# A change to a kernel

A Trainium2 kernel in raw Bass. Each change is traced through the code before it is run; then its result is given, and at the end why.

## The inputs

From the reference program:

~~~python
D_MODEL = 1024
BATCH = 1
SEQ = 256
DEPTH = 2
MEM_LEN = 256
MLA_HEADS = 8
MLA_NOPE_DIM = 64
MLA_ROPE_DIM = 32
MLA_V_DIM = 64
Q_LORA_RANK = 384
KV_LORA_RANK = 256
ROPE_THETA = 10000.0
DIL_HEADS = 8
DIL_HEAD_DIM = 64
DIL_PATTERNS = ((128, 1), (512, 4), (2048, 16))
N_BUCKETS = 32
MAX_DISTANCE = 2048
X_HEADS = 4
X_HEAD_DIM = D_MODEL // X_HEADS
D_FF = 4 * D_MODEL
Q_BLOCK = 128
EPS = 1e-6
MLA_WIDTH = MLA_HEADS * MLA_V_DIM
DIL_WIDTH = DIL_HEADS * DIL_HEAD_DIM
MIX_WIDTH = MLA_WIDTH + DIL_WIDTH
MLA_QK_DIM = MLA_NOPE_DIM + MLA_ROPE_DIM
IN_WIDTH = Q_LORA_RANK + KV_LORA_RANK + MLA_ROPE_DIM + 3 * DIL_WIDTH
DEPTH_2 = 1
D_MIX = D_MODEL
HEAD_DIM = 64
SG_WIDTH = D_MIX // 2
SG_GROUPS = SG_WIDTH // HEAD_DIM
SG_CHUNK = 128
NSA_WIDTH = D_MIX - SG_WIDTH
NSA_HEADS = NSA_WIDTH // HEAD_DIM
NSA_KV_HEADS = 2
NSA_GROUP = NSA_HEADS // NSA_KV_HEADS
KV_WIDTH = NSA_KV_HEADS * HEAD_DIM
N_BRANCH = 3
CMP_BLOCK = 32
CMP_STRIDE = 16
CMP_HIDDEN = 256
SLC_BLOCK = 64
def setup_inputs(seed=0):
    out = dict(first_inputs(seed))
    for name, value in second_inputs(seed + 1).items():
        if name != "x":
            out[name + "_2"] = value
    return out
def setup_inputs(seed=0):
    import zlib
    import numpy as np
    out = dict(_drawn_inputs(seed))
    spreads = {}
    factors = {'norm_mix_g_2': 2.695,
     'sg_ln_g_2': 8.0,
     'sg_ln_b_2': 8.0,
     'sg_b_2': 2.82,
     'q_norm_g_2': 8.0,
     'k_norm_g_2': 8.0,
     'cmp_b1_2': 8.0,
     'cmp_b2_2': 8.0,
     'mix_out_g_2': 3.217,
     'norm_mem_g_2': 8.0,
     'mem_kv_norm_g_2': 8.0,
     'mem_q_norm_g_2': 8.0,
     'mem_k_norm_g_2': 8.0,
     'norm_ffn_g_2': 7.173}
    for name, (base, spread) in spreads.items():
        noise = np.random.default_rng([zlib.crc32(name.encode()), seed]).standard_normal(out[name].shape)
        drawn = base * np.exp(spread * noise) if base else spread * noise
        out[name] = __import__('jax').numpy.asarray(drawn.astype(out[name].dtype))
    for name, factor in factors.items():
        out[name] = (out[name] * factor).astype(out[name].dtype)
    return out
~~~

## The kernel

This version passes the check below. Parts that the changes do not touch are left out, as marked.

~~~python
from contextlib import ExitStack
import numpy as np
import concourse.bass as bass
from concourse import mybir
F32 = mybir.dt.float32
F32R = mybir.dt.float32r
I32 = mybir.dt.int32
ALU = mybir.AluOpType
ACT = mybir.ActivationFunctionType
AX = mybir.AxisListType
P = 128
T = 256
TI = T // P
D = 1024
KD = D // P
EPS = 1e-6
DEPTH = 2
SLAB = 8 * 256
RAW = 2
RING = 3
P_RING, PT_RING = 4, 2
N_BANKS = 8
NEG = -1.0e30
Q_RANK, KV_RANK, ROPE = 384, 256, 32
HEADS = 8
# ... lines 26 to 33 left out
C_IDENT, C_SEL, C_BLOCK, C_CAUSAL = 0, 128, 256, 384
# ... lines 35 to 38 left out
C_END = 1228
def shape_constants():
# ... lines 41 to 80 left out
PER = {
# ... lines 82 to 84 left out
    "slab_hi": 64, "act_hi": 32, "eps_sq": 3, "square": 24, "sq_half": 2, "root": 7, "c_square": 1, "c_hi": 5, "kpe": 1,
    "v_evac": 6, "probs": 16, "pt_a": 8, "xkv_evac": 8, "o_hi": 8, "a_evac": 12, "h_sq": 16,
    "slab_lo": 64, "act_lo": 32, "rstd": 4, "back_inv": 3, "x_back": 8, "both_roots": 1, "gains": 1, "g_next": 1, "rope_k": 1, "c_fold": 2, "sum_fold": 6, "z_evac": 20, "c_norm": 2,
# ... lines 88 to 90 left out
CREDIT = ["slab_lo", "root", "a_evac", "up_scaled", "x_new"]
TE_ORDER = (
# ... lines 93 to 96 left out
    + [("scores", u) for u in range(7, 10)] + [("ot", 0), ("ot", 1), ("slab", 13), ("slab", 14),
     ("turn", 6), ("scores", 10), ("turn", 7), ("slab", 15), ("pv", 6), ("pv", 7), ("scores", 11), ("turn", 8),
     ("turn", 9), ("slab", 16), ("pv", 8), ("pv", 9), ("turn", 10), ("turn", 11), ("slab", 17), ("pv", 10),
     ("pv", 11), ("slab", 18), ("ot", 2), ("ot", 3), ("half", 19), ("half", 20), ("rest", 19), ("rest", 20), ("slab", 21),
     ("slab", 22), ("values", 23), ("stat", 2), ("values_rest", 23), ("pair", 24), ("stat", 3), ("slab", 26),
     ("scores", 12), ("scores", 13), ("slab", 27), ("turn", 12), ("turn", 13), ("scores", 14), ("scores", 15),
     ("pv", 12), ("pv", 13), ("turn", 14), ("turn", 15),
     ("half", 28), ("pv", 14), ("pv", 15), ("half", 29), ("rest", 28), ("rest", 29), ("slab", 30), ("slab", 31),
# ... lines 105 to 111 stand in the diff
          ("slab", 25): ("mo0", 2)}
TE_ORDER_2 = (
    [("pair", 0), ("stat", 0), ("slab", 2), ("slab", 3), ("slab", 4), ("hs", 0), ("hs", 1), ("sgw", 0), ("sgw", 1),
# ... lines 115 to 119 left out
     ("turn", 7)] + [("mem", b) for b in range(4)] + [("cturn", 0), ("slab", 14), ("pv", 6), ("pv", 7), ("scores", 10),
     ("cpv", 0), ("cpv", 1), ("slab", 15), ("scores", 11), ("turn", 8), ("turn", 9), ("slab", 16), ("hs", 4), ("pv", 8),
     ("pv", 9), ("turn", 10), ("turn", 11), ("sgu", 0), ("sgu", 1), ("hb", 4), ("hs", 5), ("slab", 17), ("pv", 10),
     ("pv", 11), ("hb", 5), ("ot", 0), ("ot", 1), ("slab", 18), ("half", 19), ("ot", 2), ("ot", 3), ("half", 20),
# ... lines 124 to 213 left out
    for first, name, signal, done in ((12, "xk", "xkv_evac", 1), (16, "xv", "xkv_evac", 5), (19, "mix", "a_evac", 1),
                                      (24, "xq", "z_evac", 17), (28, "xo", "a_evac", 5)):
# ... lines 216 to 259 left out
def gain_rows_2(A):
    def rows(name):
        return A[name + "_2"][0].rearrange("(r c) -> r c", c=P)
    return [
        (N_MIX, rows("norm_mix_g")), (N_MEM, rows("norm_mem_g")), (N_KV, rows("mem_kv_norm_g")),
        (N_FFN, rows("norm_ffn_g")), (N_B1, A["cmp_b1_2"][0].rearrange("a (r c) -> (a r) c", c=P)),
        (N_MQ, rows("mem_q_norm_g")), (N_MK, rows("mem_k_norm_g")), (N_SGB, A["sg_b_2"][0]),
        (N_Q, A["q_norm_g_2"]), (N_K, A["k_norm_g_2"][0]), (N_B2, A["cmp_b2_2"][0]),
        (N_POS, A["cmp_pos_2"][0].rearrange("a (r e) c -> (a r) (e c)", e=2)),
    ]
def build(nc, A, out):
    ctx = ExitStack()
    with ctx:
        def sem(name):
            return ctx.enter_context(nc.semaphore(name))
        def sb(name, shape, dt=F32, on=ctx):
            return on.enter_context(nc.sbuf_tensor(name, shape, dt))
        raw = sb("raw", [P, RAW, SLAB])
        w_hi = sb("w_hi", [P, RING, SLAB], F32R)
        w_lo = sb("w_lo", [P, RING, SLAB], F32R)
        x_t = sb("x_t", [P, KD, T])
        neg_max = sb("neg_max", [P, 48])
        act_hi = sb("act_hi", [P, KD, T], F32R)
        act_lo = sb("act_lo", [P, KD, T], F32R)
        mem_t = sb("mem_t", [P, KD, T])
        cst = sb("cst", [P, C_END])
# ... lines 286 to 290 left out
        g_pre = sb("g_pre", [P, DEPTH + 1, 8])
# ... lines 292 to 306 left out
        with early:
            q_t = sb("q_t", [P, HEADS, T], on=early)
            k_t = sb("k_t", [P, HEADS, T], on=early)
            v_mla = sb("v_mla", [P, TI, 512], on=early)
# ... lines 311 to 319 left out
        banks = [ctx.enter_context(nc.psum_tensor(f"bank{b}", [P, 512], F32)) for b in range(N_BANKS)]
        toep_rows = nc.dram_tensor("toep_rows", [HEADS, 512], F32, kind="Internal").ap()
        toep_skew = nc.dram_tensor("toep_skew", [HEADS, P, 512], F32, kind="Internal").ap()
        sig = {name: sem(name) for name in PER}
        raw_loaded = [sem(f"raw_loaded{r}") for r in range(RAW)]
# ... lines 325 to 330 stand in the diff
        i_stat = sem("i_stat")
        i_inv = sem("i_inv")
        i_scaled = sem("i_scaled")
        i_step = sem("i_step")
        i_arg = sem("i_arg")
        i_sin = sem("i_sin")
        i_tables = sem("i_tables")
        out_stored = sem("out_stored")
        once = {name: sem("b2_" + name) for name in ONCE}
        def value(name, layer, n):
            return layer * PER[name] + (n + (PER[name] if name in CREDIT else 0))
        ident = cst[:, C_IDENT:C_IDENT + P]
        sel = cst[:, C_SEL:C_SEL + P]
        ones = sb("ones", [P, P])
        causal = cst[:, C_CAUSAL:C_CAUSAL + T]
        eps = cst[:, C_COL + 4:C_COL + 5]
        def twice(ap):
            return ap.unsqueeze(1).broadcast_to([ap.shape[0], 2, T])
        def halves(bank):
            return bank.rearrange("p (a t) -> p a t", a=2)
        def slab_source(l, s):
            def cols(name, a, b, r0=0, r1=D):
                return A[name][l, r0:r1, a:b].rearrange("(k p) n -> p k n", p=P)
            w_in = [(0, 256), (256, 512), (672, 928), (512, 672), (928, 1184), (1184, 1440),
                    (1440, 1696), (1696, 1952), (1952, 2208)]
            if s < 9:
                return cols("w_in", *w_in[s])
            if s < 11:
                return cols("w_uq", 384 * (s - 9), 384 * (s - 8), 0, Q_RANK)
            if s == 11:
                return cols("w_ukv", 0, 1024, 0, KV_RANK)
            if s == 23:
                return cols("w_xv", 768, 1024)
            for first, name in ((12, "w_xk"), (16, "w_xv"), (19, "w_mix_out"), (24, "w_xq"), (28, "w_xo")):
                if s < first + 4 - (name == "w_xv"):
                    return cols(name, 256 * (s - first), 256 * (s - first + 1))
            if s < 48:
                return cols("w_up", 256 * (s - 32), 256 * (s - 31))
            b, c = divmod(s - 48, 4)
            return cols("w_down", 256 * b, 256 * b + 256, D * c, D * (c + 1))
# ... lines 371 to 379 left out
        def slab_source_2(s):
# ... lines 381 to 387 left out
            if s < 9:
                kind, half = divmod(s - 5, 2)
# ... lines 390 to 431 left out
            r = src[:, 0:ra * rb].rearrange("p (a b) -> p a b", a=ra)
            return [(d[:, :, x0:x1], r[:, :, y0:y1]) for (x0, x1), (y0, y1) in pieces]
        def slot(layer, s):
# ... lines 435 to 441 stand in the diff
            views = pieces(s if s < 64 else 0, w_hi[:, slot(layer, s)], raw[:, s % RAW])
            for n, (d, r) in enumerate(views):
                ins = act.activation(d, r, ACT.Copy)
            ins.then_inc(sig["slab_hi"], 1)
        def split_lo(dve, layer, s):
            dve.wait_ge(sig["slab_hi"], value("slab_hi", layer, s + 1))
            sp = s if s < 64 else 0
            pieces = split_views_2 if second(layer) else split_views
            for (d, r), (h, _) in zip(pieces(sp, w_lo[:, slot(layer, s)], raw[:, s % RAW]),
# ... lines 451 to 456 stand in the diff
        USES_2 = bank_uses_2()
        INDEX_2 = {u[0]: n for n, u in enumerate(USES_2)}
# ... lines 459 to 462 left out
        def bank(use, layer=0):
            return banks[(INDEX_2 if second(layer) else INDEX)[use] % N_BANKS]
# ... lines 465 to 478 left out
        def products3(pe, o, stat_hi, stat_lo, mov_hi, mov_lo, first, last):
            pe.matmul(o, stat_hi, mov_hi, start=first, stop=False)
            pe.matmul(o, stat_hi, mov_lo, start=False, stop=False)
            return pe.matmul(o, stat_lo, mov_hi, start=False, stop=last)
        def w_view(layer, s, cols):
            return (w_hi[:, slot(layer, s)].rearrange("p (k n) -> p k n", n=cols),
                    w_lo[:, slot(layer, s)].rearrange("p (k n) -> p k n", n=cols))
        def columns_slab(pe, layer, s, o, src_hi, src_lo, ready=None, first=True, last=True):
            pe.wait_ge(sig["slab_lo"], value("slab_lo", layer, s + 1))
            wh, wl = w_view(layer, s, 256)
            for m in range(2):
                c = slice(128 * m, 128 * m + 128)
                for k in range(8):
                    if ready is not None and m == 0:
                        ready(k)
                    ins = products3(pe, o[:, T * m:T * m + T], wh[:, k, c], wl[:, k, c],
                                    src_hi[:, k], src_lo[:, k], first and k == 0, last and k == 7)
# ... lines 496 to 504 stand in the diff
                    wh, wl = w_view(layer, s + n, 256)
                    if second(layer) and s + n == 1:
                        tiles.append((o[:, 0:T], wh[:, k, 0:P], wl[:, k, 0:P], act_hi[:, k], act_lo[:, k], True))
                        for i in range(TI):
                            t = slice(P * i, P * i + P)
                            tiles.append((o[:, T + P * i:T + P * i + P], act_hi[:, k, t], act_lo[:, k, t],
                                          wh[:, k, P:2 * P], wl[:, k, P:2 * P], False))
                    else:
                        for m in range(2):
                            tiles.append((o[:, T * m:T * m + T], wh[:, k, P * m:P * m + P], wl[:, k, P * m:P * m + P],
                                          act_hi[:, k], act_lo[:, k], m == 0))
                for dst, stat_hi, stat_lo, mov_hi, mov_lo, opens in tiles:
                    pe.matmul(dst, stat_hi, mov_hi, start=k == 0 and opens, stop=False, skip_group_check=True)
                    if mov_hi.shape[-1] == T:
# ... lines 519 to 522 left out
                for dst, stat_hi, stat_lo, mov_hi, mov_lo, opens in tiles:
                    if mov_hi.shape[-1] == T:
# ... lines 525 to 528 left out
        def half_slab(pe, layer, s, o, src_hi, src_lo, half, opens):
            pe.wait_ge(sig["slab_lo"], value("slab_lo", layer, s + 1))
# ... lines 531 to 541 left out
        def rows_slab(pe, layer, s, o, src_hi, src_lo):
            pe.wait_ge(sig["slab_lo"], value("slab_lo", layer, s + 1))
# ... lines 544 to 550 left out
        def unit(u):
            if u < 2:
                return 0, range(u, HEADS, 2), 1
            first = 4 * (u % 2) + u // 4
# ... lines 555 to 591 left out
        kc = flat(qk_dil)[:, 1792:1856].rearrange("p (v n) -> p v n", v=2)
        kc_raw = flat(qk_dil)[:, 1856:1886]
        gate_rows = sq_next[0:24, 0:T]
# ... lines 595 to 600 stand in the diff
        @block.sync
# ... lines 602 to 622 stand in the diff
                n = int(np.prod(src.shape[1:]))
                dst = raw[:, s % RAW, 0:n]
                if s in (3, 4):
                    dst = dst.rearrange("p (k v n) -> p k v n", k=8, v=2)
                    for v in range(2):
                        sp.dma_start(dst[:, :, v], src[:, :, v]).then_inc(raw_loaded[s % RAW], 16)
                else:
                    sp.dma_start(dst.rearrange("p (k n) -> p k n", k=src.shape[1]), src)\
                        .then_inc(raw_loaded[s % RAW], 16)
            for b in range(4):
                sp.wait_ge(once["out_evac"], b + 1)
                sp.dma_start(out[0, :, 256 * b:256 * b + 256].rearrange("(i p) n -> p i n", p=P), out_rows[:, b])\
                    .then_inc(out_stored, 16)
            sp.wait_ge(out_stored, 16 * 4)
        @block.gpsimd
        def _(pool):
# ... lines 639 to 643 left out
            def add_new_squares(layer, norm):
                for j in range(2):
                    pool.wait_ge(sig["square"], value("square", layer, 4 * norm + 2 * j + 2))
                    first, second_ = (qk_dil[:, 4 * j + 2 * n:4 * j + 2 * n + 2, :] for n in range(2))
                    pool.tensor_tensor(first, first, second_, ALU.add).then_inc(sig["sumsq"], 1)
            pool.memset(v_mla[:, 0, 0:2 * P], 0.0).then_inc(i_clear, 1)
# ... lines 650 to 661 stand in the diff
                              ("pre_mlp_g", G_PRE_MLP), ("post_mlp_g", G_POST_MLP),
                              ("q_norm_g", G_Q), ("kv_norm_g", G_KV)):
                n = A[name].shape[1] // P
                pool.dma_start(v_mla[row:row + n, 0, 0:2 * P].rearrange("r (l c) -> r l c", l=DEPTH),
                               A[name].rearrange("l (r c) -> r l c", c=P)).then_inc(i_load["gains"], 16)
            add_squares(0, 0)
            pool.wait_ge(i_evac, 6)
            pool.dma_start(toep_rows, qk_dil[0:HEADS, 0:2, :].rearrange("h a b -> h (a b)"))\
                .then_inc(i_load["rows"], 16)
            pool.wait_ge(i_load["rows"], 16)
            pool.dma_start(toep_skew, bass.AP(toep_rows.tensor, 0, [[512, HEADS], [0, P], [1, 512]]))\
                .then_inc(i_load["skew"], 16)
            pool.wait_ge(i_load["skew"], 16)
            pool.dma_start(toep[:, :, :], bass.AP(toep_skew.tensor, P - 1, [[511, P], [P * 512, HEADS], [1, T]]))\
                .then_inc(i_load["toep"], 16)
# ... lines 677 to 686 left out
            pool.dma_start(sg_w, A["sg_w_2"][0].rearrange("g t s -> t g s")).then_inc(once["sgw_loaded"], 16)
            pool.wait_ge(sig["slab_used"], value("slab_used", DEPTH - 1, 64))
            pool.dma_start(mem_rows_2, A["mem_2"][0].rearrange("(i p) n -> p i n", p=P))\
                .then_inc(once["mem_loaded"], 16)
            pool.wait_ge(once["cin"], 1)
            pool.dma_start(out_gain, bass.AP(A["mix_out_g_2"].tensor, 0, [[0, P], [512, 2], [1, 512]]))\
# ... lines 693 to 703 left out
                pool.tensor_tensor(b_tok[:, n % TI], b_tok[:, n % TI], o_tok[:, n % TI, :], ALU.add)\
                    .then_inc(once["b_sum"], 1)
            add_squares(DEPTH, 1)
# ... lines 707 to 721 stand in the diff
                        src_ready(k)
                    name = "act_hi" if n == 8 else "c_hi"
                    act.activation(dst[:, k], src[:, k], ACT.Copy, scale=gains[:, gain + k:gain + k + 1])\
                        .then_inc(sig[name], 1)
                    if square is not None and k % 2:
                        if gains is g_cur or gains is g_next:
                            act.activation(qk_dil[:, k - 1:k + 1, :], src[:, k - 1:k + 1], ACT.Square)\
                                .then_inc(sig["square"], 1)
                        else:
                            squares(layer, square, k // 2, src[:, k - 1:k + 1])
                    if square in (2, 4, 6) and (gains is g_cur or gains is g_next) and k == 2:
                        act.activation(eps_tile, branch_root, ACT.Square, scale=(8 * EPS) ** 0.5)\
                            .then_inc(sig["eps_sq"], 1)
# ... lines 735 to 753 left out
            def branch_out(layer, norm, first_slab, first, per_bank=1):
                name = {2: "mix", 4: "xo", 6: "down"}[norm]
                pos = {2: 1, 4: 3, 6: 5}[norm]
                for b in range(4):
# ... lines 758 to 760 left out
                    if b == 3 and norm > 2:
# ... lines 762 to 767 left out
                        act.activation(qk_dil[:, 7, :], bank(f"{name}3b")[:, T:2 * T], ACT.Copy).then_inc(sig["a_evac"], 1)
# ... lines 769 to 795 left out
            def turned_out(layer, u):
# ... lines 797 to 799 left out
                act.activation(p_t[:, u % PT_RING, :], bank(f"turn{u}", layer)[:, :], ACT.Copy)\
                    .then_inc(sig["pt_a"], 1)
            def o_part(layer, b, tile0, i):
                act.wait_ge(sig["o_turned"], value("o_turned", layer, b + 1))
                act.activation(o_hi[:, tile0:tile0 + 4, P * i:P * i + P],
                               bank(f"ot{b}", layer)[:, :].rearrange("p (a t) -> p a t", a=4), ACT.Copy)\
                    .then_inc(sig["o_hi"], 1)
            def head_part(layer, b, tile0, used):
# ... lines 808 to 816 stand in the diff
            for i in range(TI):
                act.activation(kx_t[:, 4 * i:4 * i + 4, :], prologue_mem[:, i, :].rearrange("p (a b) -> p a b", a=4),
                               ACT.Square, accum_out=row_sum[:, i:i + 1]).then_inc(i_stat, 1)
            act.wait_ge(i_load["cst"], 16)
# ... lines 821 to 823 left out
            squares(0, 0, 2, x_t[:, 4:6])
            split_hi(act, 0, 2)
            squares(0, 0, 3, x_t[:, 6:8])
            act.wait_ge(i_arg, 1)
            act.activation(rope[:, :], rope_k[:, :], ACT.Sin).then_inc(i_sin, 1)
            act.wait_ge(i_evac, 8)
            for layer in range(DEPTH):
                act.wait_ge(sig["gains"], value("gains", layer, 1))
                split_hi(act, layer, 3)
                (x_root_of if layer else root_of)(layer, 0, "stat0", T + TI)
                if layer == 0:
                    for b in range(4):
                        act.wait_ge(i_turned, 9 + b)
                        act.activation(mem_t[:, 2 * b:2 * b + 2, :], halves(banks[4 + b][:, :]), ACT.Copy)\
# ... lines 838 to 854 left out
                act.activation(k_t[64:P, :, :], bank("kpe")[64:P, 0:T].unsqueeze(1).broadcast_to([64, HEADS, T]),
                               ACT.Copy).then_inc(sig["kpe"], 1)
                split_hi(act, layer, 9)
                def values_out(b):
                    act.wait_ge(sig["slab_used"], value("slab_used", layer, 8 + b))
                    for t in range(TI):
                        act.activation(v_dil[:, t, T * b:T * b + T], bank(f"z{7 + b}")[:, T * t:T * t + T],
                                       ACT.Copy, scale=rstd[:, T + t:T + t + 1]).then_inc(sig["v_evac"], 1)
# ... lines 863 to 881 left out
                for t in range(TI):
# ... lines 883 to 886 left out
                    act.activation(v_mla[:, t, :], bank(f"uv{t}")[:, :], ACT.Copy).then_inc(sig["v_evac"], 1)
# ... lines 888 to 929 left out
                act.activation(vx[:, :, 3 * T:4 * T], halves(bank("xv3")[:, :]), ACT.Copy).then_inc(sig["xkv_evac"], 1)
# ... lines 931 to 949 left out
                scaled_hi(layer, 24, x_t, act_hi, G_PRE_MLP, square=4,
                          src_ready=lambda k: act.wait_ge(sig["x_new"], value("x_new", layer, 8 + k + 1)))
# ... lines 952 to 959 left out
                scaled_hi(layer, 32, x_t, act_hi, 0, square=6, gains=g_next,
                          src_ready=lambda k: act.wait_ge(sig["x_new"], value("x_new", layer, 16 + k + 1)))
# ... lines 962 to 974 left out
            def hidden_tanh(kind):
# ... lines 976 to 979 left out
                act.activation(ch_hi[:, c], ch_z[:, c], ACT.Copy, scale=0.5).then_inc(once["ch_hi"], 1)
# ... lines 981 to 1019 left out
            act.activation(cin_hi, cin, ACT.Copy).then_inc(once["cin_hi"], 1)
# ... lines 1021 to 1026 left out
            for n in range(2):
                act.wait_ge(once["sgw_turned"], n + 1)
                act.activation(sg_w[:, 4 * n:4 * n + 4], bank(f"sgw{n}", DEPTH)[:, :].rearrange(
                    "p (g t) -> p g t", g=4), ACT.Copy).then_inc(once["sgw_evac"], 1)
# ... lines 1031 to 1043 left out
            act.activation(gate_rows, bank("gates", DEPTH)[0:24, 0:T], ACT.Copy).then_inc(once["gate_rows"], 1)
# ... lines 1045 to 1088 left out
            for k in range(8):
                act.wait_ge(once["mem_turned"], k // 2 + 1)
                act.activation(act_hi[:, k], bank(f"mem{k // 2}", DEPTH)[:, T * (k % 2):T * (k % 2) + T], ACT.Copy,
                               scale=g_2[:, N_KV + k:N_KV + k + 1]).then_inc(sig["act_hi"], 1)
# ... lines 1093 to 1148 left out
            scaled_hi(DEPTH, 16, x_t, act_hi, N_MEM, square=1, gains=g_2,
                      src_ready=updated(0, [[22, 23], [24], [], []]))
# ... lines 1151 to 1164 left out
            scaled_hi(DEPTH, 24, x_t, act_hi, N_FFN, square=2, gains=g_2,
                      src_ready=updated(4, [[], [28], [], []]))
# ... lines 1167 to 1171 left out
            def rows_out(b):
                act.wait_ge(once["out_turned"], b + 1)
                act.activation(out_rows[:, b], halves(bank(f"out{b}", DEPTH)[:, :]), ACT.Copy)\
# ... lines 1175 to 1182 left out
        def _(dve):
            step = [0]
            def chained(ins):
                step[0] += 1
# ... lines 1187 to 1193 stand in the diff
                dve.tensor_copy(x_t[:, 2 * b:2 * b + 2, :], halves(banks[b][:, :])).then_inc(i_evac, 1)
            def inverse_root(layer, stat, dst, src):
                n = nth(stat) if second(layer) else {0: 1, 1: 2, 3: 3, 5: 4}[stat]
# ... lines 1197 to 1199 left out
            def rest(layer, name, n, src, gain, hi, lo, gains=g_cur):
                hi_name = "act_hi" if name == "act_lo" else "c_hi"
                k = (n - 1) % 8
                dve.wait_ge(sig[hi_name], value(hi_name, layer, n))
                dve.scalar_tensor_tensor(lo[:, k], src[:, k], gains[:, gain + k:gain + k + 1],
                                         hi[:, k].bitcast(F32), ALU.mult, ALU.subtract).then_inc(sig[name], 1)
# ... lines 1206 to 1253 left out
            def head_rest(layer, b, tile0):
                dve.wait_ge(sig["o_hi"], value("o_hi", layer, b + 1))
                dve.tensor_tensor(o_lo[:, tile0:tile0 + 2, :], halves(bank(f"o{b}", layer)[:, :]),
                                  o_hi[:, tile0:tile0 + 2, :].bitcast(F32), ALU.subtract).then_inc(sig["o_lo"], 1)
# ... lines 1258 to 1263 left out
            def residual(layer, stat, norm, a_first, gain, next_first, next_gain, next_gains=g_cur):
                factor = branch_root if norm or layer == 0 else down_inverse
                def times_root(k):
                    dve.tensor_tensor(x_t[:, k], x_t[:, k], factor, ALU.mult).then_inc(sig["x_part"], 1)
# ... lines 1268 to 1276 left out
                for k in range(8):
# ... lines 1278 to 1280 left out
                    dve.scalar_tensor_tensor(x_t[:, k], qk_dil[:, k], g_cur[:, gain + k:gain + k + 1],
                                             x_t[:, k], ALU.mult, ALU.add).then_inc(sig["x_new"], 1)
# ... lines 1283 to 1305 left out
            def rescaled(layer, norm):
                dve.wait_ge(sig["square"], value("square", layer, 8 * norm + 12))
                for j in range(4):
                    pair = x_t[:, 2 * j:2 * j + 2, :]
                    dve.tensor_tensor(pair, pair, twice(back_scale), ALU.mult).then_inc(sig["x_back"], 1)
                dve.wait_ge(sig["x_back"], value("x_back", layer, 4 * norm + 4))
            def hidden_up(layer, used, split):
                for b in range(17):
# ... lines 1314 to 1320 left out
                        split_lo(dve, layer, split + b)
                    if b:
                        dve.wait_ge(sig["h_sq"], value("h_sq", layer, b))
# ... lines 1324 to 1331 stand in the diff
            rows = banks[4][:, 0:2 * P].rearrange("p (l g) -> p l g", l=DEPTH)
            dve.tensor_copy(g_all[:, :, :], rows[:, :, 0:G_PITCH]).then_inc(i_evac, 1)
# ... lines 1334 to 1341 stand in the diff
            for i in range(TI):
                dve.tensor_scalar(prologue_mem[:, i, :], prologue_mem[:, i, :], row_inv[:, i:i + 1], None, ALU.mult)\
                    .then_inc(i_scaled, 1)
            split_lo(dve, 0, 2)
            dve.wait_ge(i_load["cst"], 16)
            dve.wait_ge(i_load["pos"], 16)
            col = cst[:, C_COL:C_COL + 8]
# ... lines 1349 to 1354 left out
            chained(dve.tensor_scalar(turns[:, :], turns[:, :], magic, None, ALU.subtract))
# ... lines 1356 to 1369 left out
            dve.wait_ge(i_evac, 8)
            for layer in range(DEPTH):
                dve.tensor_copy(g_cur[:, :], g_all[:, layer, :]).then_inc(sig["gains"], 1)
                dve.wait_ge(sig["gains"], value("gains", layer, 1))
# ... lines 1374 to 1379 left out
                dve.wait_ge(i_load["rows"], 16)
# ... lines 1381 to 1407 left out
                dve.wait_ge(i_load["toep"], 16)
# ... lines 1409 to 1527 left out
                dve.tensor_copy(g_next[:, :], g_pre[:, layer + 1, :]).then_inc(sig["g_next"], 1)
# ... lines 1529 to 1661 left out
            dve.tensor_tensor(cin_lo, cin, cin_hi.bitcast(F32), ALU.subtract).then_inc(once["cin_lo"], 1)
# ... lines 1663 to 1761 left out
            for k in range(8):
                dve.wait_ge(sig["act_hi"], v2("act_hi", 10 + k - k % 2))
                dve.scalar_tensor_tensor(act_lo[:, k], bank(f"mem{k // 2}", DEPTH)[:, T * (k % 2):T * (k % 2) + T],
                                         g_2[:, N_KV + k:N_KV + k + 1], act_hi[:, k].bitcast(F32),
                                         ALU.mult, ALU.subtract).then_inc(sig["act_lo"], 1)
# ... lines 1767 to 1875 left out
        def _(pe):
            def turn_rows(rows, first_bank):
                for b in range(4):
                    for k in range(2):
                        for i in range(TI):
                            ins = pe.transpose(banks[first_bank + b][:, T * k + P * i:T * k + P * i + P],
                                               rows[:, i, P * (2 * b + k):P * (2 * b + k) + P], ident)
                    ins.then_inc(i_turned, 1)
# ... lines 1884 to 1898 stand in the diff
            ins.then_inc(i_turned, 1)
            pe.wait_ge(i_load["gains_2"], 16 * len(gain_rows_2(A)))
            pe.transpose(banks[7][:, 0:P], v_mla[:, 1, 0:P], ident).then_inc(i_turned, 1)
# ... lines 1902 to 1909 stand in the diff
                    pe.matmul(b[:, 0:T], ident, cst[:, 0:T], start=True, stop=True)
            def weights_first(layer, s, use, n):
                b = open_bank(pe, layer, use)
                pe.wait_ge(sig["slab_lo"], value("slab_lo", layer, s + 1))
                w = w_hi[:, slot(layer, s)]
# ... lines 1915 to 1920 left out
            def last_slab(layer, s, outs, src_hi, src_lo, opens, n):
                pe.wait_ge(sig["slab_lo"], value("slab_lo", layer, s + 1))
                wh, wl = w_view(layer, s, 256)
                for m, o in enumerate(outs):
                    c = slice(P * m, P * m + P)
# ... lines 1926 to 2046 left out
            def slab(layer, s):
                names = [u for u, _, _ in slab_banks(s)]
                if s in (9, 10):
                    wh, wl = w_view(layer, s, 512)
                    pe.wait_ge(sig["slab_lo"], value("slab_lo", layer, s + 1))
# ... lines 2052 to 2063 left out
                elif s == 11:
                    pe.wait_ge(sig["slab_lo"], value("slab_lo", layer, s + 1))
# ... lines 2066 to 2090 left out
                elif s < 48:
# ... lines 2092 to 2097 left out
                    columns_slab(pe, layer, s, b, *((o_hi, o_lo) if from_o else (act_hi, act_lo)), ready=wait)
# ... lines 2099 to 2110 left out
            def down_slab(layer, s, outs, c, apart):
                pe.wait_ge(sig["slab_lo"], value("slab_lo", layer, s + 1))
# ... lines 2113 to 2134 left out
            def half(layer, s):
# ... lines 2136 to 2142 left out
            def values_of(layer, s, o, tiles):
                wh, wl = w_view(layer, s, 256)
                for k in tiles:
                    for i in range(TI):
                        t = slice(P * i, P * i + P)
                        dst = o[:, T * i:T * i + T]
                        pe.matmul(dst, act_hi[:, k, t], wh[:, k], start=k == 0 and i == 0, stop=False, skip_group_check=True)
                        pe.matmul(dst, act_hi[:, k, t], wl[:, k], start=False, stop=False, skip_group_check=True)
                        ins = pe.matmul(dst, act_lo[:, k, t], wh[:, k], start=False, stop=k == 7, skip_group_check=True)
                return ins
            def values(layer, s):
                o = open_bank(pe, layer, slab_banks(s)[0][0])
                pe.wait_ge(sig["slab_lo"], value("slab_lo", layer, s + 1))
# ... lines 2156 to 2158 left out
            steps = {"values": values, "values_rest": values_rest, "half": half, "rest": rest_of, "slab": slab, "pair": pair, "stat": stat, "kpe": kpe, "scores": scores, "turn": turn, "pv": pv, "ot": turn_o}
            for layer in range(DEPTH):
                for kind, n in TE_ORDER:
# ... lines 2162 to 2167 stand in the diff
                        pe.wait_ge(i_mem_evac, 4)
                    if (kind, n) == ("slab", 34):
                        weights_first(layer, 34, "up2", 6)
                    if (kind, n) == ("half", 19):
# ... lines 2172 to 2179 left out
            def head_sums(n):
                b = open_bank(pe, DEPTH, f"hs{n}")
                pe.wait_ge(once["hs_square"], n + 1)
                if n == 3:
                    pe.matmul(b[:, 0:30], cst[:, C_BLOCK:C_BLOCK + P], head_sq[:, n % 2, 0:30], start=True, stop=True)\
                        .then_inc(once["hs_mm"], 1)
                    return
                over = cst[:, C_BLOCK:C_BLOCK + P:64] if n < 4 else ones[:, 0:1]
# ... lines 2188 to 2338 left out
            def slab_2(s):
                names = [u for u, _, _ in slab_banks_2(s)]
                act_parts, o_parts = (act_hi, act_lo), (o_hi, o_lo)
                if s == 2:
                    b = open_bank(pe, DEPTH, names[0])
                    pe.wait_ge(sig["slab_lo"], v2("slab_lo", s + 1))
# ... lines 2345 to 2354 left out
                elif 5 <= s < 9:
                    kind, half = divmod(s - 5, 2)
                    b = open_bank(pe, DEPTH, names[0]) if half == 0 else bank(f"ch{kind}", DEPTH)
                    pe.wait_ge(sig["slab_lo"], v2("slab_lo", s + 1))
# ... lines 2359 to 2365 left out
                elif s == 10:
                    b = open_bank(pe, DEPTH, names[0])
                    pe.wait_ge(sig["slab_lo"], v2("slab_lo", s + 1))
# ... lines 2369 to 2377 left out
                elif s == 9:
                    b = open_bank(pe, DEPTH, names[0])
                    pe.wait_ge(sig["slab_lo"], v2("slab_lo", s + 1))
# ... lines 2381 to 2387 left out
                elif s in (25, 26):
                    wh, wl = w_view(DEPTH, s, 512)
                    pe.wait_ge(sig["slab_lo"], v2("slab_lo", s + 1))
# ... lines 2391 to 2428 left out
def kernel(**inputs):
# ... lines 2430 to 2433 left out
    arrays, A = {}, {}
    for name, a in inputs.items():
        a = np.ascontiguousarray(a)
        arrays[f"in_{name}_dram"] = a
        A[name] = nc.dram_tensor(f"in_{name}_dram", a.shape, mybir.dt.from_np(a.dtype), kind="ExternalInput").ap()
# ... lines 2439 to 2442 left out
~~~

## The check

Each version is built for the chip and then run in the instruction-level simulator with its race detector on. The run must end, and the outputs must be finite and agree with the reference within bounds. A version can fail by a data race, a semaphore race, a deadlock, NaN or inf, wrong values, a read of memory that it has not written, or a refusal by the build. The simulator fills memory that was never written with NaN and refuses most reads of bytes that still belong to an earlier tile.

## Change 1, to the kernel above

~~~diff
--- before.py
+++ after.py
@@ -105,7 +105,7 @@
      ("stat", 4), ("pair", 32), ("stat", 5)]
     + [("slab", s) for s in range(34, 64)] + [("stat", 6)])
 FIRST_VALUES = 4
-FIRST_CONSTANTS = 7
+FIRST_CONSTANTS = 12
 WARM = {("pair", 0): ("z0", 4),
         ("pair", 32): ("up0", 3), }
 WARM_2 = {("pair", 0): ("y0", 4), ("hq", 6): ("hs6", 2), ("hb", 6): ("scores12", 3), ("scores", 12): ("scores12", 3),
@@ -325,6 +325,8 @@
         i_load = {n: sem("i_" + n) for n in ("cst", "x", "mem", "gains", "pos", "relb", "rows", "skew", "toep", "gains_2",
                                          "ident", "first_gain")}
         i_clear = sem("i_clear")
+        i_half_hi = sem("i_half_hi")
+        i_half_lo = sem("i_half_lo")
         i_turned = sem("i_turned")
         i_evac = sem("i_evac")
         i_mem_evac = sem("i_mem_evac")
@@ -435,7 +437,7 @@
             return (64 * layer + s) % RING
         def split_hi(act, layer, s):
             loads = s // RAW + 1 + (second(layer) and s >= 3)
-            act.wait_ge(raw_loaded[s % RAW], layer * (16 * 32) + 16 * loads)
+            act.wait_ge(raw_loaded[s % RAW], layer * (16 * 32) + 16 * (loads + 1))
             if 64 * layer + s >= RING:
                 act.wait_ge(sig["slab_used"], value("slab_used", layer, s - RING + 1))
             pieces = split_views_2 if second(layer) else split_views
@@ -451,6 +453,8 @@
                                       pieces(sp, w_hi[:, slot(layer, s)], raw[:, s % RAW])):
                 ins = dve.tensor_tensor(d, r, h.bitcast(F32), ALU.subtract)
             ins.then_inc(sig["slab_lo"], 1)
+        def first_half(s, tile):
+            return tile[:, s].rearrange("p (h n) -> p h n", h=2)
         USES = bank_uses()
         NU = len(USES)
         INDEX = {u[0]: n for n, u in enumerate(USES) if u}
@@ -496,9 +500,15 @@
             ins.then_inc(sig["slab_used"], 1)
         def slab_pair(pe, layer, s, names, ready):
             outs = [open_bank(pe, layer, name) for name in names]
+            first = layer == 0 and s == 0
             for n in range(2):
-                pe.wait_ge(sig["slab_lo"], value("slab_lo", layer, s + n + 1))
+                if first:
+                    pe.wait_ge(i_half_lo, n + 1)
+                else:
+                    pe.wait_ge(sig["slab_lo"], value("slab_lo", layer, s + n + 1))
             for k in range(8):
+                if first and k == 4:
+                    pe.wait_ge(sig["slab_lo"], value("slab_lo", 0, 2))
                 pe.wait_ge(sig["act_hi"], value("act_hi", layer, ready + k + 1))
                 tiles = []
                 for n, o in enumerate(outs):
@@ -595,6 +605,7 @@
         part_128, eps_sq_128 = row_sum[:, 40:44], small[:, 14:15]
         head_inv = (small[:, 0:8], row_inv[:, 40:48])
         out_rows = flat(qk_dil).rearrange("p (b i n) -> p b i n", b=4, i=TI)
+        first_gain = v_mla[0:8, 1, P:3 * P].rearrange("r (l c) -> r l c", l=DEPTH)
         prologue_x = flat(q_t).rearrange("p (i n) -> p i n", i=TI)
         prologue_mem = flat(k_t).rearrange("p (i n) -> p i n", i=TI)
         block = ctx.enter_context(nc.Block())
@@ -602,21 +613,36 @@
         def _(sp):
             for name in CREDIT:
                 sp.sem_inc(sig[name], PER[name])
+            sp.dma_start(first_gain, A["pre_mix_g"].rearrange("l (r c) -> r l c", c=P)).then_inc(i_load["first_gain"], 16)
             sp.dma_start(ident, A["shape_constants"][:, C_IDENT:C_IDENT + P]).then_inc(i_load["ident"], 16)
             sp.dma_start(q_t[:, :, :].rearrange("p a b -> p (a b)").rearrange("p (i n) -> p i n", i=TI),
                          A["x"][0].rearrange("(i p) n -> p i n", p=P)).then_inc(i_load["x"], 16)
             def load(layer, s):
+                if (layer, s) in ((0, 0), (0, 1)):
+                    return
                 sp.wait_ge(sig["slab_lo"], value("slab_lo", layer, s - RAW + 1))
                 src = slab_source(layer, s)
                 a, b = src.shape[1], src.shape[2]
                 sp.dma_start(raw[:, s % RAW, 0:a * b].rearrange("p (k n) -> p k n", k=a), src)\
                     .then_inc(raw_loaded[s % RAW], 16)
+            for half in range(2):
+                for s in range(2):
+                    sp.dma_start(raw[:, s, 1024 * half:1024 * half + 1024].rearrange("p (k n) -> p k n", k=4),
+                                 slab_source(0, s)[:, 4 * half:4 * half + 4, :]).then_inc(raw_loaded[s], 16)
+            sp.dma_start(cst[:, P:C_END], A["shape_constants"][:, P:C_END]).then_inc(i_load["cst"], 16)
+            sp.dma_start(k_t[:, :, :].rearrange("p a b -> p (a b)").rearrange("p (i n) -> p i n", i=TI),
+                         A["mem"][0].rearrange("(i p) n -> p i n", p=P)).then_inc(i_load["mem"], 16)
+            sp.wait_ge(i_clear, 4)
+            for row, src in gain_rows_2(A):
+                n = src.shape[0]
+                dst = v_mla[row:row + n, 1, 0:P]
+                if src.shape[1] < P:
+                    dst = dst.rearrange("r (a c) -> r a c", a=2)
+                    src = bass.AP(src.tensor, src.offset, [[64, n], [0, 2], [1, 64]])
+                sp.dma_start(dst, src).then_inc(i_load["gains_2"], 16)
             for layer in range(DEPTH):
                 for s in range(64):
                     load(layer, s)
-                    if (layer, s) == (0, 1):
-                        sp.dma_start(k_t[:, :, :].rearrange("p a b -> p (a b)").rearrange("p (i n) -> p i n", i=TI),
-                                     A["mem"][0].rearrange("(i p) n -> p i n", p=P)).then_inc(i_load["mem"], 16)
             for s in range(59):
                 sp.wait_ge(sig["slab_lo"], v2("slab_lo", s - RAW + 1))
                 src = slab_source_2(s)
@@ -650,12 +676,9 @@
             pool.memset(small[0:33, 0:8], 1.0).then_inc(i_clear, 1)
             pool.memset(ones[:, :], 1.0).then_inc(i_clear, 1)
             pool.memset(v_mla[:, 1, 0:P], 0.0).then_inc(i_clear, 1)
-            pool.memset(v_mla[:, 1, P:3 * P], 0.0).then_inc(i_clear, 1)
-            pool.wait_ge(i_clear, 5)
+            pool.wait_ge(i_clear, 4)
             pool.dma_start(vx[:, 0, 0:T].bitcast(I32), bass.AP(A["positions"].tensor, 0, [[0, P], [1, T]]))\
                 .then_inc(i_load["pos"], 16)
-            pool.dma_start(v_mla[0:8, 1, P:3 * P].rearrange("r (l c) -> r l c", l=DEPTH),
-                           A["pre_mix_g"].rearrange("l (r c) -> r l c", c=P)).then_inc(i_load["first_gain"], 16)
             pool.dma_start(small[0:32, 0:8], A["rel_bias"]).then_inc(i_load["relb"], 16)
             for name, row in (("pre_mix_g", G_PRE_MIX), ("post_mix_g", G_POST_MIX), ("mem_g", G_MEM),
                               ("pre_xattn_g", G_PRE_X), ("post_xattn_g", G_POST_X),
@@ -707,15 +730,6 @@
             add_squares(DEPTH, 2)
         @block.scalar
         def _(act):
-            act.dma_start(cst[:, P:C_END], A["shape_constants"][:, P:C_END]).then_inc(i_load["cst"], 16)
-            act.wait_ge(i_clear, 4)
-            for row, src in gain_rows_2(A):
-                n = src.shape[0]
-                dst = v_mla[row:row + n, 1, 0:P]
-                if src.shape[1] < P:
-                    dst = dst.rearrange("r (a c) -> r a c", a=2)
-                    src = bass.AP(src.tensor, src.offset, [[64, n], [0, 2], [1, 64]])
-                act.dma_start(dst, src).then_inc(i_load["gains_2"], 16)
             def scaled_hi(layer, first, src, dst, gain, n=8, src_ready=None, square=None, gains=g_cur, k0=0, k1=None):
                 for k in range(k0, n if k1 is None else k1):
                     if src_ready is not None:
@@ -808,9 +822,18 @@
                 act.wait_ge(sig["pv"], value("pv", layer, used))
                 act.activation(o_hi[:, tile0:tile0 + 2, :], halves(bank(f"o{b}", layer)[:, :]), ACT.Copy)\
                     .then_inc(sig["o_hi"], 1)
-            scaled_hi(0, 0, x_t, act_hi, 0, gains=g_pre[:, 0, :], src_ready=lambda k: act.wait_ge(i_evac, 2 + k // 2))
-            split_hi(act, 0, 0)
-            split_hi(act, 0, 1)
+            def first_hi(half):
+                for s in range(2):
+                    act.wait_ge(raw_loaded[s], 16 * (half + 1))
+                    act.activation(first_half(s, w_hi)[:, half], first_half(s, raw)[:, half], ACT.Copy)\
+                        .then_inc(sig["slab_hi"] if half else i_half_hi, 1)
+            def first_x(k0, k1):
+                scaled_hi(0, 0, x_t, act_hi, 0, gains=g_pre[:, 0, :], k0=k0, k1=k1,
+                          src_ready=lambda k: act.wait_ge(i_evac, 2 + k // 2))
+            first_x(0, 2)
+            first_hi(0)
+            first_x(2, 8)
+            first_hi(1)
             squares(0, 0, 0, x_t[:, 0:2])
             squares(0, 0, 1, x_t[:, 2:4])
             act.wait_ge(i_load["mem"], 16)
@@ -1187,7 +1210,7 @@
                 ins.then_inc(i_step, 1)
                 dve.wait_ge(i_step, step[0])
             dve.wait_ge(i_turned, 1)
-            dve.tensor_copy(g_pre[:, 0:DEPTH, :], banks[6][:, 0:2 * P].rearrange("p (l g) -> p l g", l=DEPTH)[:, :, 0:8])\
+            dve.tensor_copy(g_pre[:, 0:DEPTH, :], banks[6][:, 0:16].rearrange("p (l g) -> p l g", l=DEPTH))\
                 .then_inc(i_evac, 1)
             for b in range(4):
                 dve.wait_ge(i_turned, b + 2)
@@ -1324,8 +1347,16 @@
                         dve.tensor_tensor(h_lo[:, 2 * b - 2:2 * b, :], halves(p_t[:, (b - 1) % PT_RING, :]),
                                           h_hi[:, 2 * b - 2:2 * b, :].bitcast(F32), ALU.subtract)\
                             .then_inc(sig["h_lo"], 1)
+            def first_lo(half):
+                for s in range(2):
+                    dve.wait_ge(sig["slab_hi"] if half else i_half_hi, s + 1)
+                    dve.tensor_tensor(first_half(s, w_lo)[:, half], first_half(s, raw)[:, half],
+                                      first_half(s, w_hi)[:, half].bitcast(F32), ALU.subtract)\
+                        .then_inc(sig["slab_lo"] if half else i_half_lo, 1)
+            first_lo(0)
             for k in range(8):
                 rest(0, "act_lo", k + 1, x_t, 0, act_hi, act_lo, g_pre[:, 0, :])
+            first_lo(1)
             dve.wait_ge(i_turned, 6)
             dve.tensor_copy(qk_dil[0:HEADS, 0:2, :], halves(banks[5][0:HEADS, :])).then_inc(i_evac, 1)
             dve.wait_ge(i_turned, 7)
@@ -1334,8 +1365,6 @@
             dve.wait_ge(i_turned, 8)
             dve.tensor_copy(g_pre[:, DEPTH, :], banks[7][:, N_MIX:N_MIX + 8])
             dve.tensor_copy(g_2[:, :], banks[7][:, 0:N_ROWS]).then_inc(i_evac, 1)
-            split_lo(dve, 0, 0)
-            split_lo(dve, 0, 1)
             dve.wait_ge(i_stat, TI + 1)
             dve.reciprocal(row_inv[:, 0:TI], root[:, 0:TI]).then_inc(i_inv, 1)
             dve.wait_ge(i_inv, 1)
@@ -1884,15 +1913,16 @@
             pe.wait_ge(i_load["ident"], 16)
             pe.wait_ge(i_load["first_gain"], 16)
             for l in range(DEPTH):
-                c = slice(P * (l + 1), P * (l + 2))
-                ins = pe.transpose(banks[6][:, P * l:P * l + P], v_mla[:, 1, c], ident)
+                ins = pe.transpose(banks[6][:, 8 * l:8 * l + 8], first_gain[:, l], ident[0:8, 0:8])
             ins.then_inc(i_turned, 1)
             pe.wait_ge(i_load["x"], 16)
             turn_rows(prologue_x, 0)
             pe.wait_ge(i_load["relb"], 16)
+            pe.wait_ge(i_clear, 2)
             pe.wait_ge(i_load["cst"], 16)
             pe.matmul(banks[5][0:HEADS, :], small[0:33, 0:HEADS], cst[0:33, C_ONEHOT:C_ONEHOT + 512],
                       start=True, stop=True).then_inc(i_turned, 1)
+            pe.wait_ge(i_clear, 4)
             pe.wait_ge(i_load["gains"], 16 * 9)
             for l in range(DEPTH):
                 ins = pe.transpose(banks[4][:, P * l:P * l + P], v_mla[:, 0, P * l:P * l + P], ident)
@@ -1902,8 +1932,6 @@
             pe.wait_ge(i_evac, 5)
             for _ in range(FIRST_CONSTANTS):
                 pe.matmul(banks[0][:, 0:T], ident, cst[:, 0:T], start=True, stop=True)
-            pe.wait_ge(i_evac, 8)
-            pe.wait_ge(i_clear, 3)
             def keep_clock(layer, use, n):
                 b = open_bank(pe, layer, use)
                 for _ in range(n):
@@ -2162,6 +2190,7 @@
                     if (kind, n) in WARM:
                         keep_clock(layer, *WARM[kind, n])
                     if (layer, kind, n) == (0, "slab", 2):
+                        pe.wait_ge(i_evac, 8)
                         pe.wait_ge(i_scaled, TI)
                         turn_rows(prologue_mem, 4)
                     if (layer, kind, n) == (0, "slab", 3):
~~~

### Trace

**Step 1. Hunks in order.**
- `FIRST_CONSTANTS` goes from 7 to 12: more warm-up matmuls into `banks[0][:, 0:T]`.
- New semaphores `i_half_hi` and `i_half_lo`.
- `split_hi` waits on `raw_loaded` for 16 more.
- `first_half` views a slab of `raw`, `w_hi` or `w_lo` as two halves of 1024 columns.
- `slab_pair`: for layer 0, s = 0, waits on `i_half_lo`, then on `slab_lo` at k = 4.
- `first_gain` is a view of `v_mla[0:8, 1, P:3*P]`.
- sync: loads the first gain, four half slabs, `cst`, `mem` and the `gains_2` rows; `load` skips (0,0) and (0,1).
- gpsimd: one memset and the gain DMA go; the wait becomes `i_clear` 4.
- scalar: its DMAs go; `first_x` and `first_hi` are interleaved.
- vector: `g_pre` is read from 16 columns of bank 6; `first_lo(0)` and `first_lo(1)` replace two `split_lo` calls.
- tensor: small transposes, waits on `i_clear` 2 and 4, and the `i_evac` 8 wait moved to slab 2.

**Step 2. Warm-up matmuls.** They write bank 0 after `pe.wait_ge(i_evac, 5)`. The vector engine's first five increments are `g_pre` and x banks 0 to 3, so bank 0 has been evacuated. The operands `ident` and `cst[:, 0:T]` were waited for through `i_load["ident"]` and `i_load["cst"]`. Five more of them change no value.

**Step 3. Totals on `raw_loaded`.** Does every later wait still match? Parity 0 in layer 0 receives 16 + 16 for s = 0, then 16 for s = 2, so 48. `split_hi(act, 0, 2)` has loads = 2 and waits for 16·3 = 48. At s = 62, loads = 32 and the wait is 528, which is 32 + 31·16. Layer 1, s = 0 waits for 512 + 32 = 544 = 528 + 16. In the second program, s = 3 has loads = 1 + 1 + 1 = 3, against one load at s = 1 and two at s = 3; the extra 16 carries through. The full counts agree.

**Step 4. The half-count wait.** The sync engine issues, with no wait between them:
`for half in range(2): for s in range(2): sp.dma_start(raw[:, s, 1024 * half:...]...).then_inc(raw_loaded[s], 16)`.
The order is (half 0, s 0), (half 0, s 1), (half 1, s 0), (half 1, s 1). `raw_loaded[0]` therefore has two DMAs in flight, and so does `raw_loaded[1]`.

The scalar engine runs `act.wait_ge(raw_loaded[s], 16 * (half + 1))`, so for half 0 it waits for 16 and then reads `first_half(s, raw)[:, 0]`, columns 0 to 1023. Which increments can make up that 16? Each DMA raises its semaphore by one per participating engine as that engine's share lands, up to 16 engines that finish independently. The page "DMA: Bandwidth & Descriptors" warns of just this: with two DMAs in flight on one semaphore, a wait for the first's 16 can pass before the first has landed, because the second's early completions fill the count. It also says that one queue does not make completion FIFO.

With numbers: if 13 engines have finished half 0 of slab 0 and 3 of those have also finished half 1, `raw_loaded[0]` is 16 while three engines' partitions of half 0 have not landed. `first_hi(0)` then reads them.

Does anything else order half 0 before that read? `first_x(0, 2)` ahead of it waits on `i_evac` 2 and `i_evac` is raised after x's transposes. The x DMA precedes the halves on the queue, and its completion says nothing about them. Nothing between the two half DMAs closes the question; there is no `sp.wait_ge` before half 1. The wait at 16 can be met by different increments.

**Step 5. The wait at 32.** `first_hi(1)` waits for `raw_loaded[s]` 32, the sum of both DMAs, and the next DMA on that semaphore is s = 2 or s = 3. That one is behind `sp.wait_ge(sig["slab_lo"], value("slab_lo", 0, s - RAW + 1))`, which is 64 + 1 = 65 for s = 2, reached only by `first_lo(1)`. So 32 is exact and only the half-0 wait is loose.

**Step 6. Other shared DMA semaphores.** `i_load["gains_2"]` is waited for at `16 * len(gain_rows_2(A))`, the full total; `i_load["gains"]` at 16·9, the full total. Neither has the fault of step 4.

**Step 7. `first_gain`.** Does anything write the bytes besides the DMA? The gpsimd memset of `v_mla[:, 1, P:3 * P]` is removed, and the remaining one covers columns 0 to 127 of that row. The transpose reads `first_gain[:, l]`, [8, 128], into `banks[6][:, 8l:8l+8]` with `ident[0:8, 0:8]`; shapes agree, and `i_load["first_gain"]` is waited for. The vector copy reads columns 0 to 15, all written.

**Step 8. The cleared rows.** The `gains_2` DMAs follow `sp.wait_ge(i_clear, 4)`, after the memset of `v_mla[:, 1, 0:P]`, the fourth of four. The tensor engine waits for `i_clear` 2 before reading `small` and 4 before `v_mla[:, 0]`, so the removed `i_clear` 3 is covered.

**Step 9. Deadlock.** Scalar: `first_x(0,2)`, `first_hi(0)`, `first_x(2,8)`, `first_hi(1)`. Vector: five evacuations, `first_lo(0)` on `i_half_hi` 1 and 2, `rest` on `act_hi` 1 to 8, `first_lo(1)` on `slab_hi` 1 and 2. Tensor: `i_turned` 6 to 8 come before `slab_pair`, needing no vector work beyond `i_evac` 5. gpsimd reaches its `gains` DMAs with no wait on these. No cycle appears.

**Step 10. Half operands on TensorE.** For k = 0 to 3 `slab_pair` reads columns below 1024 of `w_hi` and `w_lo`, written before `i_half_lo` 1 and 2. At k = 4 it waits for `slab_lo` 66, credit 64 plus two. That matches.

**Step 11. The moved `i_evac` 8.** Banks 4, 5 and 7 are read by the vector engine until `i_evac` 8. Whether a use before slab 2, such as `stat0`, opens one of those banks depends on `bank_uses` and the start of `TE_ORDER`, which are left out, so this stays open.

**Step 12. Forecast.** The half-0 wait of step 4 is the earliest fault on the page: a threshold of 16 on a semaphore that two unordered DMAs raise. Its consequence would be a read of `raw` before its bytes land, so a data race, or a read of unwritten memory, is the next name for the same place. The race detector should name the wait itself first, a semaphore race.

Verdict before the run: it fails with a semaphore race (chance of passing: 10 in 100).

### Result

The version failed with a semaphore race.

~~~text
SemaphoreRace: Activation (I-560) waits for semaphore $151 raw_loaded0 >= 16, which can be met by SP (I-60) (incremented it to 16) and also by SP (I-62) (incremented it to 32): on hardware the wait may pass after either.
~~~

## Trying a fix

Step 4 found this fault. The message's Activation wait for `raw_loaded0` at 16 is `first_hi(0)` for `s` = 0; SP I-60 and I-62 are the two half copies of slab 0. `raw_loaded[1]` has the same slip. Each first half needs its own semaphore, and `split_hi` its old totals.

~~~diff
--- before.py
+++ after.py
@@ -328,4 +328,5 @@
         i_half_hi = sem("i_half_hi")
         i_half_lo = sem("i_half_lo")
+        i_half_raw = [sem(f"i_half_raw{s}") for s in range(2)]
         i_turned = sem("i_turned")
         i_evac = sem("i_evac")
@@ -438,5 +439,5 @@
         def split_hi(act, layer, s):
             loads = s // RAW + 1 + (second(layer) and s >= 3)
-            act.wait_ge(raw_loaded[s % RAW], layer * (16 * 32) + 16 * (loads + 1))
+            act.wait_ge(raw_loaded[s % RAW], layer * (16 * 32) + 16 * loads)
             if 64 * layer + s >= RING:
                 act.wait_ge(sig["slab_used"], value("slab_used", layer, s - RING + 1))
@@ -629,5 +630,6 @@
                 for s in range(2):
                     sp.dma_start(raw[:, s, 1024 * half:1024 * half + 1024].rearrange("p (k n) -> p k n", k=4),
-                                 slab_source(0, s)[:, 4 * half:4 * half + 4, :]).then_inc(raw_loaded[s], 16)
+                                 slab_source(0, s)[:, 4 * half:4 * half + 4, :])\
+                        .then_inc(raw_loaded[s] if half else i_half_raw[s], 16)
             sp.dma_start(cst[:, P:C_END], A["shape_constants"][:, P:C_END]).then_inc(i_load["cst"], 16)
             sp.dma_start(k_t[:, :, :].rearrange("p a b -> p (a b)").rearrange("p (i n) -> p i n", i=TI),
@@ -825,5 +827,5 @@
             def first_hi(half):
                 for s in range(2):
-                    act.wait_ge(raw_loaded[s], 16 * (half + 1))
+                    act.wait_ge(raw_loaded[s] if half else i_half_raw[s], 16)
                     act.activation(first_half(s, w_hi)[:, half], first_half(s, raw)[:, half], ACT.Copy)\
                         .then_inc(sig["slab_hi"] if half else i_half_hi, 1)
~~~

Each of the four half copies now raises a semaphore on which no other copy is in flight, so every wait for 16 has one source. Slab 2 raises `raw_loaded[0]` to 32 only after `slab_lo` 65, behind the wait for 16, and `split_hi` waits for 32. The risks are two more semaphores, and a fault hidden until now, above all the moved `i_evac` 8 wait against left-out bank uses. Both look smaller than the chance of a clean run. Chance of passing: 83 in 100.

The patched version passed the check.

The run confirms the patched version in the simulator; it was not run on a chip. The patch cures the fault: all four half copies stay in flight together, so the split loads and the interleaved halves remain, and no overlap is given up. It costs two more semaphores. Dropping the `+ 1` in `split_hi` follows from the moved increment and was not tested alone. The forecast's worry over `i_evac` 8 rested on left-out lines.

## Why change 1 failed

The deciding rule is in the Trainium skill, "DMA: Bandwidth & Descriptors": engines finish independently, so with two DMAs in flight on one semaphore a wait for the first's 16 can pass before the first has landed; the page's advice is one semaphore per slot in flight. By that page the fault is real on a chip: `act.activation` could read stale `raw` bytes (not run). In the passing kernel `load` issued one DMA per slab and waited on `slab_lo` before reusing its `raw` slot, so in layers 0 and 1 each threshold in `split_hi` counted whole loads.

The trace in hindsight. The forecast was right, and step 4 decided it. Step 5 also holds: the next load on each of these semaphores lies behind `slab_lo`, and that is why half 1's wait stays exact in the patched version, at 16 in place of 32. Step 3's totals hold for the failing version; in the patched version each is 16 lower, as `split_hi` now asks.

Step 11 rested on left-out lines. The patched version keeps that moved `i_evac` 8 wait, so its doubt is settled for the simulator only. Step 12 put the semaphore race first, as the run did. No second fault was named.

To carry over. When several DMAs raise one semaphore and a consumer waits for part of their count, check each increment that the wait does not count: it is safe if it is ordered after the wait, or after the increments that the wait counts. If it is ordered after neither, give the DMAs separate semaphores, order them, or wait for the total of all that can be in flight.
